# A change to a kernel

A Trainium2 kernel in Tile. Each change is traced through the code before it is run; then its result is given, and at the end why.

## The inputs

From the reference program:

~~~python
D_MODEL = 1024
BATCH = 1
SEQ = 512
DEPTH = 2
N_HEADS = 16
HEAD_DIM = 64
ATTN_WIDTH = N_HEADS * HEAD_DIM
DILATED_PATTERNS = ((128, 1), (512, 4), (2048, 16))
N_GROUPS = len(DILATED_PATTERNS)
FOX_Q_BLOCK = 128
ROT_DIM = HEAD_DIM // 4
ROPE_THETA = 500000.0
D_FF = -(-8 * D_MODEL // (3 * 256)) * 256
RMS_EPS = 1e-6
NEG_INF = -1e30
N_MIXERS = 2
N_A_LAYERS = (DEPTH + 1) // 2
N_B_LAYERS = DEPTH // 2
N_LRU = (DEPTH + 1) // 2
N_RET = DEPTH // 2
D_RNN = 3 * D_MODEL // 2
N_GATE_BLOCKS = 16
BLOCK_W = D_RNN // N_GATE_BLOCKS
CONV_W = 4
C_RG = 8.0
RET_HEADS = D_MODEL // 256
QK_HEAD = 256
V_HEAD = 2 * QK_HEAD
QK_DIM = RET_HEADS * QK_HEAD
V_DIM = RET_HEADS * V_HEAD
CHUNK = 128
ROPE_BASE = 10000.0
GN_EPS = 1e-5
_drawn_inputs = setup_inputs
def setup_inputs(seed=0):
    out = dict(first_inputs(seed))
    for name, value in second_inputs(seed + 1).items():
        if name != "x":
            out[name + "_2"] = value
    return out
def setup_inputs(seed=0):
    import zlib
    import numpy as np
    out = dict(_drawn_inputs(seed))
    spreads = {}
    factors = {'a_norm': 3.685, 'b_norm': 3.298, 'lru_b_a_2': 8.0, 'lru_b_x_2': 7.492}
    for name, (base, spread) in spreads.items():
        noise = np.random.default_rng([zlib.crc32(name.encode()), seed]).standard_normal(out[name].shape)
        drawn = base * np.exp(spread * noise) if base else spread * noise
        out[name] = __import__('jax').numpy.asarray(drawn.astype(out[name].dtype))
    for name, factor in factors.items():
        out[name] = (out[name] * factor).astype(out[name].dtype)
    return out
~~~

## The kernel

This version passes the check below. Parts that the changes do not touch are left out, as marked.

~~~python
import math
from contextlib import ExitStack, contextmanager
import numpy as np
import concourse.bass as bass
import concourse.tile as tile
from concourse import bass_isa, mybir
from concourse._compat import with_exitstack
F32 = mybir.dt.float32
F32R = mybir.dt.float32r
AF = mybir.ActivationFunctionType
ALU = mybir.AluOpType
RED = bass_isa.ReduceOp
P = 128
S = 512
HALF = S // 2
D = 1024
KC = D // P
NPAIR = 8
NF = 22
DFF = NF * P
DRNN = 1536
NCH = DRNN // P
RMS_EPS = 1e-6
GN_EPS = 1e-5
NEG = -1e30
UNIT = 1024
_PAR = {}
# ... lines 28 to 35 left out
NPAR = _npar
_CST = {}
# ... lines 38 to 44 left out
NCST = _ncst
NKEEP = 384
NUNITS = 352 + 12 + 16 + 8
PSB = {"mm": 3, "sc": 2, "pv": 2, "sm": 1}
CYCLE = ("mm", "sc", "pv", "mm", "sc", "pv", "mm")
@with_exitstack
def block_kernel(ctx: ExitStack, tc: tile.TileContext, xT, wall, par_d, cst_d, outT, rec):
    nc = tc.nc
    V, A, G, T = nc.vector, nc.scalar, nc.gpsimd, nc.tensor
    keep = ctx.enter_context(tc.tile_pool(name="keep", bufs=1))
    hp = ctx.enter_context(tc.tile_pool(name="hp", bufs=1))
    wp = ctx.enter_context(tc.tile_pool(name="wp", bufs=3))
    small = ctx.enter_context(tc.tile_pool(name="small", bufs=6))
    pp = ctx.enter_context(tc.tile_pool(name="pp", bufs=1, space=bass.MemoryType.PSUM))
    uid = [0]
    where = {}
    def nm(s):
        uid[0] += 1
        return f"{s}{uid[0]}"
    @contextmanager
    def room(name, **tags):
        with tc.tile_pool(name=name, bufs=1) as pool:
            was = {t: where.get(t) for t in tags}
            for t, n in tags.items():
                where[t] = (pool, n)
            yield
            where.update(was)
    def gen(tag, dt=F32, cols=S):
        pool, n = where[tag]
        return pool.tile([P, cols], dt, tag=tag, name=nm(tag), bufs=n)
    ctx.enter_context(room("base", x=16, t=5, c=4, n=4))
    turn = [0]
    def psum(tag="mm"):
        if tag == "any":
            turn[0] += 1
            tag = CYCLE[turn[0] % len(CYCLE)]
        return pp.tile([P, S], F32, tag=tag, name=nm("ps"), bufs=PSB[tag])
    def sm(n):
        return small.tile([P, n], F32, tag=f"sm{n}", name=nm("sm"))
    def f32(t):
        return t.bitcast(F32)
    units = {}
    wpos = [0]
    def issue(u):
        if u in units or u >= NUNITS:
            return
        raw = wp.tile([P, UNIT], F32, tag="wr", name=nm("wr"), bufs=2)
        hi = wp.tile([P, UNIT], F32R, tag="wh", name=nm("wh"))
        nc.sync.dma_start(raw, wall[u])
        A.copy(hi, raw)
        lo = wp.tile([P, UNIT], F32R, tag="wl", name=nm("wl"))
        V.tensor_tensor(lo, raw, f32(hi), ALU.subtract)
        units[u] = (hi, lo)
    def wget(spec, width=P):
        a = wpos[0]
        wpos[0] += width
        u, c = a // UNIT, a % UNIT
        assert c + width <= UNIT
        rec.append((a, width, spec))
        issue(u)
        issue(u + 1)
        hi, lo = units[u]
        return hi[:, c : c + width], lo[:, c : c + width]
    def wblk(name, k, c0, width=P):
        return wget((name, k * P, c0), width)
    def mm3(o, w, x, start, stop):
        T.matmul(o, w[0], x[0], start=start, stop=False)
        T.matmul(o, w[0], x[1], start=False, stop=False)
        T.matmul(o, w[1], x[0], start=False, stop=stop)
    def proj(name, c0, xs, tag="any", o=None, tok=None):
        first = o is None
        if first:
            o = psum(tag)
        n = len(xs)
        for k in range(n):
            w = wblk(name, k, c0)
            if tok is None:
                mm3(o, w, xs[k], k == 0, k == n - 1)
            else:
                ts_ = slice(tok * HALF, (tok + 1) * HALF)
                mm3(o[:, ts_], w, [x[:, ts_] for x in xs[k]], k == 0 and first, k == n - 1 and not first)
        return o
    cst = keep.tile([P, NKEEP], F32, tag="cst", name="cst")
    par = keep.tile([P, NPAR], F32, tag="par", name="par")
    def C(name):
        o, n = _CST[name]
        return cst[:, o : o + n]
    def pcol(name, i):
        o, _ = _PAR[name]
        return par[:, o + i : o + i + 1]
    ident, ones = C("ident"), C("ones")
    h = [hp.tile([P, S], F32, tag=f"h{k}", name=f"h{k}") for k in range(KC)]
# ... lines 137 to 140 left out
    nc.gpsimd.dma_start(cst, cst_d[:, :NKEEP])
    def load_const(name, i=0, tag="c"):
        o, _ = _CST[name]
        t = gen(tag)
        nc.gpsimd.dma_start(t, cst_d[:, o + i * S : o + (i + 1) * S])
        return t
    def split(src, gcol, tag):
        hi = gen(tag, F32R)
        lo = gen(tag, F32R)
        split_to((hi, lo), src, gcol)
        return hi, lo
    def split_to(parts, src, gcol, sl=slice(None)):
        hi, lo, src = parts[0][:, sl], parts[1][:, sl], src[:, sl]
        if gcol is None:
            A.copy(hi, src)
            V.tensor_tensor(lo, src, f32(hi), ALU.subtract)
        else:
            A.activation(hi, src, AF.Copy, scale=gcol)
            V.scalar_tensor_tensor(lo, src, gcol, f32(hi), ALU.mult, ALU.subtract)
    class SumSq:
        def __init__(self, n=S):
            self.acc, self.n = None, n
        def add(self, src, scale=None):
            sq = gen("n")[:, : self.n]
            if scale is None:
                A.activation(sq, src, AF.Square)
            else:
                A.activation(sq, src, AF.Square, scale=scale)
            if self.acc is None:
                self.acc = sq
            else:
                G.tensor_tensor(self.acc, self.acc, sq, ALU.add)
    def colsums(accs, perm=False):
        o = psum("sm")
        ls = [a[:, t * P : (t + 1) * P] for a in accs for t in range(a.shape[1] // P)]
        if perm:
            v = accs[0].rearrange("p (l c) -> p c l", c=4)
            ls += [v[:, c, :] for c in range(4)]
        for t, l in enumerate(ls):
            T.matmul(o[:, t : t + 1], l, ones[:, 0:1], start=(t == 0), stop=(t == len(ls) - 1), skip_group_check=True)
        return o[:, : len(ls)]
    def rsqrt_cols(v, n):
        s = sm(8)[:, :n]
        A.sqrt(s, v)
        r = sm(8)[:, :n]
        V.reciprocal(r, s)
        t = sm(8)[:, :n]
        V.tensor_tensor(t, r, r, ALU.mult)
        V.tensor_tensor(t, t, v, ALU.mult)
        V.tensor_scalar(t, t, -0.5, 1.5, ALU.mult, ALU.add)
        r2 = small.tile([P, 8], F32, tag="rc", name=nm("rc"))[:, :n]
        V.tensor_tensor(r2, r, t, ALU.mult)
        return r2
    def bcast(rc, rb):
        n = rb.shape[1] // P
        dg = gen("n")
        for t in range(n):
            V.tensor_scalar(dg[:, t * P : (t + 1) * P], ident, rc[:, t : t + 1], None, ALU.mult)
        o = psum("sm")
        T.matmul(o[:, : n * P], ones, dg[:, : n * P], start=True, stop=True)
        A.copy(rb, o[:, : n * P])
        return rb
    def make_r(acc, n, eps, perm=False, rb=None, tag="c"):
        o = colsums([acc], perm)
        m = o.shape[1]
        v = sm(8)[:, :m]
        V.tensor_scalar(v, o, 1.0 / n, eps, ALU.mult, ALU.add)
        rc = rsqrt_cols(v, m)
        if rb is None:
            rb = gen(tag)
        return bcast(rc, rb), rc
    xs = []
    ss = SumSq()
    for k in range(KC):
        xs.append(split(h[k], pcol("a_norm", k), "x"))
        ss.add(h[k])
    rb, rc = make_r(ss.acc, D, RMS_EPS, perm=True)
    rotc, rots = load_const("rotc"), load_const("rots")
    V.tensor_tensor(rotc, rotc, rb, ALU.mult)
    V.tensor_tensor(rots, rots, rb, ALU.mult)
    shuf = [8 + i for i in range(8)] + list(range(8)) + list(range(16, 32))
    def pv_(t):
        return t.rearrange("p (l c) -> p c l", c=4)
    def cv_(t):
        return t.rearrange("p (c l) -> p c l", c=4)
    def rot_evac(o, permuted):
        a, b = gen("t"), gen("t")
        V.tensor_tensor(a, o, rotc, ALU.mult)
        V.stream_shuffle(b, o, shuf)
        G.tensor_tensor(b, b, rots, ALU.mult)
        q = gen("q")
        if permuted:
            V.tensor_tensor(cv_(q), pv_(a), pv_(b), ALU.add)
        else:
            V.tensor_tensor(q, a, b, ALU.add)
        return q
    def v_tile(tag, n, ws, order, rcol):
        vt = gen(tag, cols=4 * n * 192)
        v4 = vt.rearrange("p (t q x) -> p t q x", t=4, x=192)
        for t in range(4):
            G.memset(v4[:, t, :, 64:128], 1.0)
        po = [psum(), psum()]
        for k in range(KC):
            w = wget((ws, k), 256)
            for t in range(4):
                l = [(pv_(x)[:, t, :] if order else x[:, t * P : (t + 1) * P]) for x in xs[k]]
                mm3(po[t // 2][:, (t % 2) * 256 : (t % 2 + 1) * 256], l, w, k == 0 and t % 2 == 0, k == KC - 1 and t % 2 == 1)
        for t in range(4):
            src = po[t // 2][:, (t % 2) * 256 : (t % 2 + 1) * 256].rearrange("p (q e d) -> p q e d", q=n, e=2)
            dst = v4[:, t].rearrange("p q (e d) -> p q e d", e=3)[:, :, 0:3:2, :]
            A.activation(dst, src, AF.Copy, scale=rcol(t))
        return v4
    def finish(pvps):
        rd, ov = gen("u"), gen("u")
        A.copy(rd[0:64], pvps[0][64:128])
        A.copy(rd[64:128], pvps[1][0:64])
        V.reciprocal(rd, rd)
        V.tensor_tensor(ov[0:64], pvps[0][0:64], rd[0:64], ALU.mult)
        V.tensor_tensor(ov[64:128], pvps[1][64:128], rd[64:128], ALU.mult)
        return ov
    def resid(m, o, gname, ss, xs):
        V.tensor_tensor(h[m], o, h[m], ALU.add)
        if xs is not None:
            xs.append(split(h[m], pcol(gname, m), "x"))
            ss.add(h[m])
    def out_part(name, ys, k0, k1, gname=None, ss=None, xs=None):
        for m in range(KC):
            o = psum()
            for k in range(k0, k1):
                mm3(o, wblk(name, k, m * P), ys[k], k == k0, k == k1 - 1)
            resid(m, o, gname, ss, xs)
    room1 = room("p1", o=10, q=12, v0=2, v1=2, s=2, u=5, mk=1)
    room1.__enter__()
    mk = gen("mk", cols=640)
    mo_ = _CST["mask0"][0]
    nc.gpsimd.dma_start(mk, cst_d[:, mo_ : mo_ + 640])
    mask0, mask1, mask2 = mk[:, :384], mk[:, 384:512], mk[:, 512:640]
    ovT = []
    v0 = None
    W4 = (64, 64, 64, 32)
    for p in range(NPAIR):
        qk = []
        for g in (1, 2, 0):
            q = rot_evac(proj("a_w_in", g * 3072 + p * P, xs, "mm"), True)
            k = rot_evac(proj("a_w_in", g * 3072 + 1024 + p * P, xs, "mm"), g > 0)
            qk.append((q, k))
        qk = [qk[2], qk[0], qk[1]]
        ps_ = []
        for hh in range(2):
            r = slice(64 * hh, 64 * hh + 64)
            s = gen("s", cols=1920)
            s1, s2, sa, sb = s[:, 0:512], s[:, 512:1024], s[:, 1024:1536], s[:, 1536:1920]
            for g, dst, mk in ((1, s1, mask1), (2, s2, mask2)):
                o = psum("sc")
                q, k = qk[g]
                for c in range(4):
                    cs = slice(c * P, (c + 1) * P)
# ... lines 298 to 322 left out
            sv = s[:, 0:1024].rearrange("p (g x) -> p g x", g=2)
            V.tensor_tensor(sv, sv, mb.unsqueeze(1).to_broadcast([P, 2, S]), ALU.subtract)
            mbv = cv_(mb)
            for j in range(4):
                V.tensor_tensor(sj[j], sj[j], mbv[:, :, 32 * j : 32 * j + W4[j]], ALU.subtract)
            A.activation(s[:, :1920], s[:, :1920], AF.Exp)
            ps_.append((s1, s2, sj))
        v1 = v_tile("v1", 2, ("v12", p), True, lambda t: rc[:, 4 + t : 5 + t])
        if p % 2 == 0:
            v0 = v_tile("v0", 2, ("v0", p), False, lambda t: rc[:, t : t + 1])
        pvps = []
        for hh in range(2):
            s1, s2, sj = ps_[hh]
            vs_ = slice(64 * hh, 64 * hh + 128)
            pvp = psum("pv")
            for g, src in ((1, s1), (2, s2)):
                for c in range(4):
                    cs = slice(c * P, (c + 1) * P)
                    T.matmul(pvp[:, cs], v1[:, c, g - 1, vs_], src[:, cs], start=(g == 1 and c == 0), stop=False, skip_group_check=True)
            pvv = cv_(pvp)
            for j in range(4):
                T.matmul(pvv[:, :, 32 * j : 32 * j + W4[j]], v0[:, j, p % 2, vs_], sj[j], start=False, stop=(j == 3), skip_group_check=True)
            pvps.append(pvp)
        ov = finish(pvps)
        hi, lo = gen("o", F32R), gen("o", F32R)
        A.copy(pv_(hi), cv_(ov))
        V.tensor_tensor(pv_(lo), cv_(ov), pv_(f32(hi)), ALU.subtract)
        ovT.append((hi, lo))
        if p == 4:
            out_part("a_w_out", ovT, 0, 4)
    out_part("a_w_out", ovT, 4, 6)
    ss0, nxs = SumSq(), []
    out_part("a_w_out", ovT, 6, 8, "ffn0", ss0, nxs)
    xs = nxs
    room1.__exit__(None, None, None)
    def ffn(i, ss, xs, after):
        rb, _ = make_r(ss.acc, D, RMS_EPS)
        with room(f"f{i}", a=28):
            for half in range(2):
                act = []
                for f in range(half * 11, half * 11 + 11):
                    og = proj(f"gu{i}", f * P, xs)
                    gs = gen("t")
                    V.tensor_tensor(gs, og, rb, ALU.mult)
                    A.activation(gs, gs, AF.Silu)
                    ou = proj(f"gu{i}", DFF + f * P, xs)
                    us = gen("t")
                    V.tensor_tensor(us, ou, rb, ALU.mult)
                    V.tensor_tensor(us, us, gs, ALU.mult)
                    act.append(split(us, None, "a"))
                for m in range(KC):
                    o = psum("any")
                    for k in range(11):
                        mm3(o, wblk(f"down{i}", half * 11 + k, m * P), act[k], k == 0, k == 10)
                    V.tensor_tensor(h[m], o, h[m], ALU.add)
                    if half == 1:
                        after(m)
    ss, nxs = SumSq(), []
    def after0(m):
        nxs.append(split(h[m], pcol("b_norm", m), "x"))
        ss.add(h[m])
    ffn(0, ss0, xs, after0)
    xs = nxs
    rb, rc = make_r(ss.acc, D, RMS_EPS)
    rb8 = gen("c")
    V.tensor_scalar(rb8, rb, 0.125, None, ALU.mult)
    zps = psum("sc")
    wz = wget(("z",), P)
    wpos[0] += UNIT - P
    for k in range(KC):
        cs = slice(16 * k, 16 * k + 16)
        mm3(zps[:16, :], [w[:, cs] for w in wz], xs[k], k == 0, k == KC - 1)
    z16 = gen("t")[:16]
    A.copy(z16, zps[:16])
    zt = psum("sc")
    for t in range(4):
        T.transpose(zt[:, 16 * t : 16 * t + 16], z16[:, t * P : (t + 1) * P], ident[:16, :16])
    z = sm(64)
    b_f = par[:, _PAR["b_f"][0] : _PAR["b_f"][0] + 16]
    for t in range(4):
        cs = slice(16 * t, 16 * t + 16)
        V.scalar_tensor_tensor(z[:, cs], zt[:, cs], rc[:, t : t + 1], b_f, ALU.mult, ALU.add)
    def log1p_exp_negabs(z, u, w, t):
# ... lines 406 to 420 left out
    V.tensor_tensor(nlf, nlf, z, ALU.subtract)
    cps = psum("sc")
    for t in range(4):
        cs = slice(16 * t, 16 * t + 16)
        for u in range(t + 1):
            T.matmul(cps[:, cs], C("tri") if u == t else ones, nlf[:, 16 * u : 16 * u + 16], start=(t == 0 and u == 0),
                     stop=(t == 3 and u == 3), skip_group_check=True)
    ncol = keep.tile([P, 64], F32, tag="ncol", name="ncol")
    V.tensor_copy(ncol, cps[:, :64])
    room2 = room("p2", o=12, q=8, v0=2, s=3, u=6, fm=1)
    room2.__enter__()
    foxmask = load_const("foxmask", tag="fm")
    ovT = []
    JO = (0, 512, 896, 1152, 1280)
    for p in range(NPAIR):
        q, k = gen("q"), gen("q")
        V.tensor_tensor(q, proj("b_w_in", p * P, xs, "mm"), rb8, ALU.mult)
        V.tensor_tensor(k, proj("b_w_in", 1024 + p * P, xs, "mm"), rb, ALU.mult)
        ps_ = []
        for hh in range(2):
            r = slice(64 * hh, 64 * hh + 64)
            hd = 2 * p + hh
            s = gen("s", cols=1280)
            sj = [s[:, JO[j] : JO[j + 1]] for j in range(4)]
# ... lines 445 to 460 left out
            for j in range(4):
                V.tensor_tensor(sj[j], sj[j], mb[:, j * P :], ALU.subtract)
            A.activation(s, s, AF.Exp)
            ps_.append(sj)
        if p % 2 == 0:
            v0 = v_tile("v0", 2, ("vb", p), False, lambda t: rc[:, t : t + 1])
        pvps = []
        for hh in range(2):
            sj = ps_[hh]
            pvp = psum("pv")
            for j in range(4):
                T.matmul(pvp[:, j * P :], v0[:, j, p % 2, 64 * hh : 64 * hh + 128], sj[j], start=(j == 0), stop=(j == 3), skip_group_check=True)
            pvps.append(pvp)
        ovT.append(split(finish(pvps), None, "o"))
        if p == 5:
            out_part("b_w_out", ovT, 0, 5)
    out_part("b_w_out", ovT, 5, 6)
    ss1, nxs = SumSq(), []
    out_part("b_w_out", ovT, 6, 8, "ffn1", ss1, nxs)
    xs = nxs
    room2.__exit__(None, None, None)
    fin = keep.tile([P, 16], F32, tag="fin", name="fin")
    gF, gF0 = fin[:, 0:8], fin[:, 8:16]
    o1, o2 = _PAR["final"][0], _PAR["pre0"][0]
    V.tensor_copy(gF, par[:, o1 : o1 + 8])
    V.tensor_tensor(gF0, par[:, o1 : o1 + 8], par[:, o2 : o2 + 8], ALU.mult)
    ss, ss2, nxs = SumSq(), SumSq(), []
    def after1(m):
        nxs.append(split(h[m], gF0[:, m : m + 1], "x"))
        ss.add(h[m])
        ss2.add(h[m], gF[:, m : m + 1])
    ffn(1, ss1, xs, after1)
    xs = nxs
    co = colsums([ss.acc, ss2.acc])
    v = sm(8)
    V.tensor_scalar(v, co[:, :8], 1.0 / D, None, ALU.mult)
    v1 = sm(8)[:, :4]
    V.tensor_scalar(v1, v[:, :4], RMS_EPS, None, ALU.add)
    r1 = rsqrt_cols(v1, 4)
    v2 = sm(8)[:, :4]
    V.tensor_tensor(v2, r1, r1, ALU.mult)
    V.tensor_tensor(v2, v2, v[:, 4:8], ALU.mult)
    V.tensor_scalar(v2, v2, RMS_EPS, None, ALU.add)
    r2 = rsqrt_cols(v2, 4)
    V.tensor_tensor(r2, r2, r1, ALU.mult)
    r12 = bcast(r2, gen("c"))
    r1b = bcast(r1, gen("c"))
    for m in range(KC):
        V.scalar_tensor_tensor(h[m], h[m], gF[:, m : m + 1], r1b, ALU.mult, ALU.mult)
    lo_ = _PAR["lam"][0]
    lam = par[:, lo_ : lo_ + 12]
    c8 = keep.tile([P, 12], F32, tag="c8", name="c8")
    nc8 = keep.tile([P, 12], F32, tag="nc8", name="nc8")
# ... lines 514 to 518 left out
    V.tensor_scalar(nc8, c8, -1.0, None, ALU.mult)
    xb = [None] * NCH
    xsp = [None] * NCH
    hs = [None] * NCH
    def lru_x(j):
        o = proj("lru_in", j * P, xs)
        t = gen("t")
        V.tensor_tensor(t, o, r12, ALU.mult)
        y = gen("y")
        V.tensor_scalar(y, t, pcol("conv_w", 36 + j), pcol("conv_b", j), ALU.mult, ALU.add)
        for i in (1, 2, 3):
            V.scalar_tensor_tensor(y[:, i:], t[:, : S - i], pcol("conv_w", (3 - i) * 12 + j), y[:, i:], ALU.mult, ALU.add)
        xb[j] = y
        xsp[j] = split(y, None, "xs")
    WIN = ((0, 1), (0, 1, 2), (1, 2))
    def lru_gates(q):
        rs, is_ = [], []
        for g, bias in (("wa", "b_a"), ("wx", "b_x")):
            for a in range(3):
                o = psum("any")
                for n, b in enumerate(WIN[a]):
                    mm3(o, wget((g, 3 * q + b, 3 * q + a)), xsp[3 * q + b], n == 0, n == len(WIN[a]) - 1)
                t = gen("ri")
                A.activation(t, o, AF.Sigmoid, bias=pcol(bias, 3 * q + a))
                (rs if g == "wa" else is_).append(t)
        for a in range(3):
            j = 3 * q + a
            V.tensor_tensor(is_[a], is_[a], xb[j], ALU.mult)
        als, ths = [], []
        for a in range(3):
            j = 3 * q + a
            al, th = gen("ri"), gen("ri")
            A.activation(al, rs[a], AF.Exp, scale=nc8[:, j : j + 1])
            A.activation(th, rs[a], AF.Tanh, scale=c8[:, j : j + 1])
            a2 = rs[a]
            A.activation(a2, al, AF.Square)
            V.scalar_tensor_tensor(th, a2, 1.0, th, ALU.add, ALU.mult)
            als.append(al)
            ths.append(th)
        for a in range(3):
            A.sqrt(ths[a], ths[a])
        for a in range(3):
            V.tensor_tensor(ths[a], ths[a], is_[a], ALU.mult)
            t = gen("hs")
            V.tensor_tensor_scan(t, als[a], ths[a], 0.0, ALU.mult, ALU.add)
            hs[3 * q + a] = t
    room3 = room("p3", hs=12)
    room3.__enter__()
    with room("p3a", y=7, xs=12, ri=14):
        for q in range(5):
            if q < 4:
                for j in range(3 * q, 3 * q + 3):
                    lru_x(j)
            if q > 0:
                lru_gates(q - 1)
    room3b = room("p3b", ys=24, os=8)
    room3b.__enter__()
    ys = []
    for j in range(NCH):
        o = proj("lru_in", DRNN + j * P, xs)
        t = gen("t")
        V.tensor_tensor(t, o, r12, ALU.mult)
        A.activation(t, t, AF.Silu)
        V.tensor_tensor(t, t, hs[j], ALU.mult)
        ys.append(split(t, None, "ys"))
    def post_proj(name, ys, tag, tok, os):
        ss = SumSq(HALF)
        ts_ = slice(tok * HALF, (tok + 1) * HALF)
        for m in range(KC):
            o = psum("any")
            n = len(ys)
            for k in range(n):
                mm3(o[:, :HALF], wblk(name, k, m * P), [y[:, ts_] for y in ys[k]], k == 0, k == n - 1)
            if tok == 0:
                os.append(gen(tag))
            A.copy(os[m][:, ts_], o[:, :HALF])
            ss.add(os[m][:, ts_])
        rb = gen("n")[:, :HALF]
        make_r(ss.acc, D, RMS_EPS, rb=rb)
        return rb
    os, xs = [], []
    rb, rcs = gen("c"), []
    for tok in range(2):
        ts_ = slice(tok * HALF, (tok + 1) * HALF)
        rp = post_proj("lru_out", ys, "os", tok, os)
        ss = SumSq(HALF)
        for m in range(KC):
            V.scalar_tensor_tensor(os[m][:, ts_], os[m][:, ts_], pcol("post0", m), rp, ALU.mult, ALU.mult)
            V.tensor_tensor(h[m][:, ts_], h[m][:, ts_], os[m][:, ts_], ALU.add)
            if tok == 0:
                xs.append((gen("x", F32R), gen("x", F32R)))
            split_to(xs[m], h[m], pcol("pre1", m), ts_)
            ss.add(h[m][:, ts_])
        _, rc = make_r(ss.acc, D, RMS_EPS, rb=rb[:, ts_])
        rcs += [rc[:, 0:1], rc[:, 1:2]]
    room3b.__exit__(None, None, None)
    room3.__exit__(None, None, None)
    cosr, sinr = load_const("cos"), load_const("sin")
    V.tensor_tensor(cosr, cosr, rb, ALU.mult)
    V.tensor_tensor(sinr, sinr, rb, ALU.mult)
    def rot_half(o1, o2):
        a, b = gen("t"), gen("t")
        V.tensor_tensor(a, o1, cosr, ALU.mult)
        V.tensor_tensor(b, o1, sinr, ALU.mult)
        c, d = gen("t"), gen("t")
        V.tensor_tensor(c, o2, sinr, ALU.mult)
        V.tensor_tensor(d, o2, cosr, ALU.mult)
        G.tensor_tensor(a, a, c, ALU.subtract)
        G.tensor_tensor(d, d, b, ALU.add)
        return split(a, None, "q"), split(d, None, "q")
    def v_part(hd, vps, ts_):
        for kk in range(KC):
            w = wblk("ret_in", kk, 2048 + hd * 512, 512)
            for t in ts_:
                l = [x[:, t * P : (t + 1) * P] for x in xs[kk]]
                mm3(vps[t], l, w, kk == 0, kk == KC - 1)
    room4 = room("p4", y1=16)
    room4.__enter__()
    room4a = room("p4a", q=11, v=9, sc=8, dec=1)
    room4a.__enter__()
    y1 = []
    for hd in range(4):
        cq = (hd * 256, hd * 256 + P, 1024 + hd * 256, 1024 + hd * 256 + P)
        vps = [None] * 4
        if hd == 0:
            vps[0], vps[1] = psum("pv"), psum("pv")
            v_part(hd, vps, (0, 1))
            qo = [psum(x) for x in ("mm", "mm", "mm", "sc")]
            for tok in range(2):
                for i, c in enumerate(cq):
                    for k in range(KC):
                        sl = slice(tok * HALF, (tok + 1) * HALF)
                        mm3(qo[i][:, sl], wblk("ret_in", k, c), [x[:, sl] for x in xs[k]], k == 0 and tok == 0, k == KC - 1 and tok == 1)
            qs, ks = rot_half(qo[0], qo[1]), rot_half(qo[2], qo[3])
            vps[2], vps[3] = psum("mm"), psum("sc")
            v_part(hd, vps, (2, 3))
        else:
            qs = rot_half(proj("ret_in", cq[0], xs, "mm"), proj("ret_in", cq[1], xs, "mm"))
            ks = rot_half(proj("ret_in", cq[2], xs, "mm"), proj("ret_in", cq[3], xs, "mm"))
            vps = [psum(x) for x in ("mm", "mm", "mm", "sc")]
            v_part(hd, vps, range(4))
        vs = [split(vps[t], rcs[t], "v") for t in range(4)]
        dec = load_const("decay", hd, "dec")
        sc = []
        for j in range(4):
            n = S - P * j
            o = psum("sc")
            for c in range(2):
                mm3(o[:, :n], [x[:, j * P : (j + 1) * P] for x in ks[c]], [x[:, j * P :] for x in qs[c]], c == 0, c == 1)
            t = gen("t")
            V.tensor_tensor(t[:, :n], o[:, :n], dec[:, :n], ALU.mult)
            hi, lo = gen("sc", F32R), gen("sc", F32R)
            A.copy(hi[:, :n], t[:, :n])
            V.tensor_tensor(lo[:, :n], t[:, :n], f32(hi)[:, :n], ALU.subtract)
            sc.append((hi[:, :n], lo[:, :n]))
        os = []
        for e in range(4):
            o = psum("pv")
            for j in range(4):
                mm3(o[:, j * P :], [x[:, e * P : (e + 1) * P] for x in vs[j]], sc[j], j == 0, j == 3)
            t = gen("y1")
            A.copy(t, o)
            os.append(t)
        acc = gen("n")
        G.tensor_tensor(acc, os[0], os[1], ALU.add)
        G.tensor_tensor(acc, acc, os[2], ALU.add)
        V.tensor_tensor(acc, acc, os[3], ALU.add)
        mo = psum("sm")
        T.matmul(mo, ones, acc, start=True, stop=True)
        ss = SumSq()
        for e in range(4):
            V.scalar_tensor_tensor(os[e], mo, -1.0 / 512, os[e], ALU.mult, ALU.add)
            ss.add(os[e])
        gb, _ = make_r(ss.acc, 512, GN_EPS, tag="n")
        for e in range(4):
            V.tensor_tensor(os[e], os[e], gb, ALU.mult)
            y1.append(os[e])
    room4a.__exit__(None, None, None)
    room4b = room("p4b", ys=32)
    room4b.__enter__()
    ys = []
    for i in range(16):
        o = proj("ret_in", 4096 + i * P, xs)
        t = gen("t")
        V.tensor_tensor(t, o, rb, ALU.mult)
        A.activation(t, t, AF.Silu)
        V.tensor_tensor(t, t, y1[i], ALU.mult)
        ys.append(split(t, None, "ys"))
    os = []
    for tok in range(2):
        ts_ = slice(tok * HALF, (tok + 1) * HALF)
        rp = post_proj("ret_out", ys, "y1", tok, os)
        for m in range(KC):
            V.scalar_tensor_tensor(os[m][:, ts_], os[m][:, ts_], pcol("post1", m), rp, ALU.mult, ALU.mult)
            V.tensor_tensor(os[m][:, ts_], os[m][:, ts_], h[m][:, ts_], ALU.add)
            (nc.sync if m % 2 else nc.scalar).dma_start(outT[m * P : (m + 1) * P, ts_], os[m][:, ts_])
    room4b.__exit__(None, None, None)
    room4.__exit__(None, None, None)
    assert (wpos[0] + UNIT - 1) // UNIT == NUNITS, wpos[0] / UNIT
def _constants():
    f = np.float32
    out = np.zeros((P, NCST), f)
    def put(name, a):
        o, n = _CST[name]
        out[:, o : o + n] = a
# ... lines 724 to 741 left out
    rc, rs = np.ones((64, S), f), np.zeros((64, S), f)
# ... lines 743 to 752 left out
    dec = []
    for hd in range(4):
# ... lines 755 to 773 left out
        elif spec[0] in ("wa", "wx"):
# ... lines 775 to 790 left out
def _pack_params(i):
    out = np.zeros((P, NPAR), np.float32)
    def put(name, v):
        o, n = _PAR[name]
        out[:, o : o + n] = np.asarray(v).reshape(n, P).T
# ... lines 796 to 811 left out
def kernel(**inputs):
# ... lines 813 to 815 left out
    W = {
# ... lines 817 to 825 left out
    def din(name, shape):
        return nc.dram_tensor(name, shape, F32, kind="ExternalInput").ap()
# ... lines 828 to 831 left out
    outT = nc.dram_tensor("out_0_dram", (D, S), F32, kind="ExternalOutput").ap()
# ... lines 833 to 845 left out
~~~

## The check

Each version is built for the chip and then run in the instruction-level simulator with its race detector on. The run must end, and the outputs must be finite and agree with the reference within bounds. A version can fail by a data race, a semaphore race, a deadlock, NaN or inf, wrong values, a read of memory that it has not written, or a refusal by the build. The simulator fills memory that was never written with NaN and refuses most reads of bytes that still belong to an earlier tile. Tile gives a tile its slot at its first write; tiles of one tag take their slots in the order in which the code first writes them, while other ready work may be reordered; a deadlock over slots is found when the kernel is built. The race detector takes semaphore waits and drains, with what follows from them, as order. Queue order serves between TensorE's matmuls and transposes, except in the row-tile case below; on another engine it does not order a compute instruction's write after an earlier compute instruction's read, whatever the distance. It also counts as data races, when nothing orders them, two engines on one PSUM bank and 32-partition quadrant, reads included; two matmuls from different row tiles of one tiling mode into one bank and quadrant; and two Pool instructions in which different Q7 cores both read or both write the same 16 partitions, the cores being counted from each operand's start partition. A wait on an engine's compute instruction covers its earlier compute instructions. Most reads of SBUF or PSUM bytes last written under another tensor's name are refused, padding included.

## Change 1, to the kernel above

~~~diff
--- before.py
+++ after.py
@@ -103,6 +103,7 @@
         rec.append((a, width, spec))
         issue(u)
         issue(u + 1)
+        issue(u + 2)
         hi, lo = units[u]
         return hi[:, c : c + width], lo[:, c : c + width]
     def wblk(name, k, c0, width=P):
@@ -200,24 +201,30 @@
         T.matmul(o[:, : n * P], ones, dg[:, : n * P], start=True, stop=True)
         A.copy(rb, o[:, : n * P])
         return rb
-    def make_r(acc, n, eps, perm=False, rb=None, tag="c"):
-        o = colsums([acc], perm)
-        m = o.shape[1]
-        v = sm(8)[:, :m]
-        V.tensor_scalar(v, o, 1.0 / n, eps, ALU.mult, ALU.add)
-        rc = rsqrt_cols(v, m)
-        if rb is None:
-            rb = gen(tag)
-        return bcast(rc, rb), rc
+    class Factor:
+        def __init__(self, acc, n, eps, perm=False, rb=None, tag="c"):
+            self.args = acc, n, eps, perm
+            self.rb, self.tag = rb, tag
+        def one(self):
+            acc, n, eps, perm = self.args
+            o = colsums([acc], perm)
+            m = o.shape[1]
+            v = sm(8)[:, :m]
+            V.tensor_scalar(v, o, 1.0 / n, eps, ALU.mult, ALU.add)
+            self.rc = rsqrt_cols(v, m)
+            return self
+        def two(self):
+            if self.rb is None:
+                self.rb = gen(self.tag)
+            bcast(self.rc, self.rb)
+            return self
     xs = []
     ss = SumSq()
     for k in range(KC):
         xs.append(split(h[k], pcol("a_norm", k), "x"))
         ss.add(h[k])
-    rb, rc = make_r(ss.acc, D, RMS_EPS, perm=True)
+    fac = Factor(ss.acc, D, RMS_EPS, perm=True)
     rotc, rots = load_const("rotc"), load_const("rots")
-    V.tensor_tensor(rotc, rotc, rb, ALU.mult)
-    V.tensor_tensor(rots, rots, rb, ALU.mult)
     shuf = [8 + i for i in range(8)] + list(range(8)) + list(range(16, 32))
     def pv_(t):
         return t.rearrange("p (l c) -> p c l", c=4)
@@ -269,7 +276,7 @@
             for k in range(k0, k1):
                 mm3(o, wblk(name, k, m * P), ys[k], k == k0, k == k1 - 1)
             resid(m, o, gname, ss, xs)
-    room1 = room("p1", o=10, q=12, v0=2, v1=2, s=2, u=5, mk=1)
+    room1 = room("p1", o=12, q=10, v0=2, v1=2, s=2, u=5, mk=1)
     room1.__enter__()
     mk = gen("mk", cols=640)
     mo_ = _CST["mask0"][0]
@@ -278,13 +285,20 @@
     ovT = []
     v0 = None
     W4 = (64, 64, 64, 32)
-    for p in range(NPAIR):
-        qk = []
+    def qk_proj(p):
+        out = {}
         for g in (1, 2, 0):
-            q = rot_evac(proj("a_w_in", g * 3072 + p * P, xs, "mm"), True)
-            k = rot_evac(proj("a_w_in", g * 3072 + 1024 + p * P, xs, "mm"), g > 0)
-            qk.append((q, k))
-        qk = [qk[2], qk[0], qk[1]]
+            q = proj("a_w_in", g * 3072 + p * P, xs, "mm")
+            if p == 0 and g == 1:
+                fac.one()
+            k = proj("a_w_in", g * 3072 + 1024 + p * P, xs, "mm")
+            if p == 0 and g == 1:
+                fac.two()
+                V.tensor_tensor(rotc, rotc, fac.rb, ALU.mult)
+                V.tensor_tensor(rots, rots, fac.rb, ALU.mult)
+            out[g] = rot_evac(q, True), rot_evac(k, g > 0)
+        return out
+    def scores(qk):
         ps_ = []
         for hh in range(2):
             r = slice(64 * hh, 64 * hh + 64)
@@ -327,9 +341,8 @@
                 V.tensor_tensor(sj[j], sj[j], mbv[:, :, 32 * j : 32 * j + W4[j]], ALU.subtract)
             A.activation(s[:, :1920], s[:, :1920], AF.Exp)
             ps_.append((s1, s2, sj))
-        v1 = v_tile("v1", 2, ("v12", p), True, lambda t: rc[:, 4 + t : 5 + t])
-        if p % 2 == 0:
-            v0 = v_tile("v0", 2, ("v0", p), False, lambda t: rc[:, t : t + 1])
+        return ps_
+    def weigh(p, ps_, v0, v1):
         pvps = []
         for hh in range(2):
             s1, s2, sj = ps_[hh]
@@ -348,25 +361,39 @@
         A.copy(pv_(hi), cv_(ov))
         V.tensor_tensor(pv_(lo), cv_(ov), pv_(f32(hi)), ALU.subtract)
         ovT.append((hi, lo))
-        if p == 4:
+    todo = None
+    for p in range(NPAIR):
+        qk = qk_proj(p)
+        if todo:
+            weigh(*todo)
+        if p == 5:
             out_part("a_w_out", ovT, 0, 4)
+        ps_ = scores(qk)
+        v1 = v_tile("v1", 2, ("v12", p), True, lambda t: fac.rc[:, 4 + t : 5 + t])
+        if p % 2 == 0:
+            v0 = v_tile("v0", 2, ("v0", p), False, lambda t: fac.rc[:, t : t + 1])
+        todo = p, ps_, v0, v1
     out_part("a_w_out", ovT, 4, 6)
+    weigh(*todo)
     ss0, nxs = SumSq(), []
     out_part("a_w_out", ovT, 6, 8, "ffn0", ss0, nxs)
     xs = nxs
     room1.__exit__(None, None, None)
     def ffn(i, ss, xs, after):
-        rb, _ = make_r(ss.acc, D, RMS_EPS)
+        fac = Factor(ss.acc, D, RMS_EPS)
         with room(f"f{i}", a=28):
             for half in range(2):
                 act = []
                 for f in range(half * 11, half * 11 + 11):
                     og = proj(f"gu{i}", f * P, xs)
-                    gs = gen("t")
+                    if f == 0:
+                        fac.one()
+                    ou = proj(f"gu{i}", DFF + f * P, xs)
+                    if f == 0:
+                        rb = fac.two().rb
+                    gs, us = gen("t"), gen("t")
                     V.tensor_tensor(gs, og, rb, ALU.mult)
                     A.activation(gs, gs, AF.Silu)
-                    ou = proj(f"gu{i}", DFF + f * P, xs)
-                    us = gen("t")
                     V.tensor_tensor(us, ou, rb, ALU.mult)
                     V.tensor_tensor(us, us, gs, ALU.mult)
                     act.append(split(us, None, "a"))
@@ -383,15 +410,15 @@
         ss.add(h[m])
     ffn(0, ss0, xs, after0)
     xs = nxs
-    rb, rc = make_r(ss.acc, D, RMS_EPS)
-    rb8 = gen("c")
-    V.tensor_scalar(rb8, rb, 0.125, None, ALU.mult)
     zps = psum("sc")
     wz = wget(("z",), P)
     wpos[0] += UNIT - P
     for k in range(KC):
         cs = slice(16 * k, 16 * k + 16)
         mm3(zps[:16, :], [w[:, cs] for w in wz], xs[k], k == 0, k == KC - 1)
+    qk0 = proj("b_w_in", 0, xs, "mm"), proj("b_w_in", 1024, xs, "mm")
+    fac = Factor(ss.acc, D, RMS_EPS).one()
+    rc = fac.rc
     z16 = gen("t")[:16]
     A.copy(z16, zps[:16])
     zt = psum("sc")
@@ -427,15 +454,21 @@
                      stop=(t == 3 and u == 3), skip_group_check=True)
     ncol = keep.tile([P, 64], F32, tag="ncol", name="ncol")
     V.tensor_copy(ncol, cps[:, :64])
-    room2 = room("p2", o=12, q=8, v0=2, s=3, u=6, fm=1)
+    rb = fac.two().rb
+    rb8 = gen("c")
+    V.tensor_scalar(rb8, rb, 0.125, None, ALU.mult)
+    room2 = room("p2", o=12, q=5, v0=2, s=6, u=6, fm=1)
     room2.__enter__()
     foxmask = load_const("foxmask", tag="fm")
     ovT = []
     JO = (0, 512, 896, 1152, 1280)
-    for p in range(NPAIR):
+    def fox_qk(p):
+        qo, ko = qk0 if p == 0 else (proj("b_w_in", p * P, xs, "mm"), proj("b_w_in", 1024 + p * P, xs, "mm"))
         q, k = gen("q"), gen("q")
-        V.tensor_tensor(q, proj("b_w_in", p * P, xs, "mm"), rb8, ALU.mult)
-        V.tensor_tensor(k, proj("b_w_in", 1024 + p * P, xs, "mm"), rb, ALU.mult)
+        V.tensor_tensor(q, qo, rb8, ALU.mult)
+        V.tensor_tensor(k, ko, rb, ALU.mult)
+        return q, k
+    def fox_scores(p, q, k):
         ps_ = []
         for hh in range(2):
             r = slice(64 * hh, 64 * hh + 64)
@@ -462,8 +495,8 @@
                 V.tensor_tensor(sj[j], sj[j], mb[:, j * P :], ALU.subtract)
             A.activation(s, s, AF.Exp)
             ps_.append(sj)
-        if p % 2 == 0:
-            v0 = v_tile("v0", 2, ("vb", p), False, lambda t: rc[:, t : t + 1])
+        return ps_
+    def fox_weigh(p, ps_, v0):
         pvps = []
         for hh in range(2):
             sj = ps_[hh]
@@ -472,9 +505,20 @@
                 T.matmul(pvp[:, j * P :], v0[:, j, p % 2, 64 * hh : 64 * hh + 128], sj[j], start=(j == 0), stop=(j == 3), skip_group_check=True)
             pvps.append(pvp)
         ovT.append(split(finish(pvps), None, "o"))
-        if p == 5:
-            out_part("b_w_out", ovT, 0, 5)
-    out_part("b_w_out", ovT, 5, 6)
+    todo = []
+    for p in range(NPAIR):
+        qk = fox_qk(p)
+        if len(todo) == 2:
+            fox_weigh(*todo.pop(0))
+        if p == 7:
+            out_part("b_w_out", ovT, 0, 4)
+        ps_ = fox_scores(p, *qk)
+        if p % 2 == 0:
+            v0 = v_tile("v0", 2, ("vb", p), False, lambda t: rc[:, t : t + 1])
+        todo.append((p, ps_, v0))
+    fox_weigh(*todo[0])
+    out_part("b_w_out", ovT, 4, 6)
+    fox_weigh(*todo[1])
     ss1, nxs = SumSq(), []
     out_part("b_w_out", ovT, 6, 8, "ffn1", ss1, nxs)
     xs = nxs
@@ -491,6 +535,7 @@
         ss2.add(h[m], gF[:, m : m + 1])
     ffn(1, ss1, xs, after1)
     xs = nxs
+    lru_o = [proj("lru_in", 0, xs)]
     co = colsums([ss.acc, ss2.acc])
     v = sm(8)
     V.tensor_scalar(v, co[:, :8], 1.0 / D, None, ALU.mult)
@@ -503,6 +548,7 @@
     V.tensor_scalar(v2, v2, RMS_EPS, None, ALU.add)
     r2 = rsqrt_cols(v2, 4)
     V.tensor_tensor(r2, r2, r1, ALU.mult)
+    lru_o.append(proj("lru_in", P, xs))
     r12 = bcast(r2, gen("c"))
     r1b = bcast(r1, gen("c"))
     for m in range(KC):
@@ -521,7 +567,7 @@
     xsp = [None] * NCH
     hs = [None] * NCH
     def lru_x(j):
-        o = proj("lru_in", j * P, xs)
+        o = lru_o[j] if j < 2 else proj("lru_in", j * P, xs)
         t = gen("t")
         V.tensor_tensor(t, o, r12, ALU.mult)
         y = gen("y")
@@ -543,7 +589,7 @@
                 (rs if g == "wa" else is_).append(t)
         for a in range(3):
             j = 3 * q + a
-            V.tensor_tensor(is_[a], is_[a], xb[j], ALU.mult)
+            G.tensor_tensor(is_[a], is_[a], xb[j], ALU.mult)
         als, ths = [], []
         for a in range(3):
             j = 3 * q + a
@@ -564,14 +610,14 @@
             hs[3 * q + a] = t
     room3 = room("p3", hs=12)
     room3.__enter__()
-    with room("p3a", y=7, xs=12, ri=14):
+    with room("p3a", y=6, xs=12, ri=12):
         for q in range(5):
             if q < 4:
                 for j in range(3 * q, 3 * q + 3):
                     lru_x(j)
             if q > 0:
                 lru_gates(q - 1)
-    room3b = room("p3b", ys=24, os=8)
+    room3b = room("p3b", ys=24)
     room3b.__enter__()
     ys = []
     for j in range(NCH):
@@ -579,38 +625,46 @@
         t = gen("t")
         V.tensor_tensor(t, o, r12, ALU.mult)
         A.activation(t, t, AF.Silu)
-        V.tensor_tensor(t, t, hs[j], ALU.mult)
+        G.tensor_tensor(t, t, hs[j], ALU.mult)
         ys.append(split(t, None, "ys"))
-    def post_proj(name, ys, tag, tok, os):
+    def post_proj(name, ys, tok, new, mid):
         ss = SumSq(HALF)
         ts_ = slice(tok * HALF, (tok + 1) * HALF)
+        os = []
         for m in range(KC):
+            if m == 2:
+                mid()
             o = psum("any")
             n = len(ys)
             for k in range(n):
                 mm3(o[:, :HALF], wblk(name, k, m * P), [y[:, ts_] for y in ys[k]], k == 0, k == n - 1)
-            if tok == 0:
-                os.append(gen(tag))
-            A.copy(os[m][:, ts_], o[:, :HALF])
-            ss.add(os[m][:, ts_])
-        rb = gen("n")[:, :HALF]
-        make_r(ss.acc, D, RMS_EPS, rb=rb)
-        return rb
-    os, xs = [], []
+            os.append(new())
+            A.copy(os[m], o[:, :HALF])
+            ss.add(os[m])
+        return os, Factor(ss.acc, D, RMS_EPS, rb=gen("n")[:, :HALF])
+    xs = []
     rb, rcs = gen("c"), []
-    for tok in range(2):
+    def lru_resid(tok, os, fac):
         ts_ = slice(tok * HALF, (tok + 1) * HALF)
-        rp = post_proj("lru_out", ys, "os", tok, os)
+        rp = fac.one().two().rb
         ss = SumSq(HALF)
         for m in range(KC):
-            V.scalar_tensor_tensor(os[m][:, ts_], os[m][:, ts_], pcol("post0", m), rp, ALU.mult, ALU.mult)
-            V.tensor_tensor(h[m][:, ts_], h[m][:, ts_], os[m][:, ts_], ALU.add)
+            V.scalar_tensor_tensor(os[m], os[m], pcol("post0", m), rp, ALU.mult, ALU.mult)
+            V.tensor_tensor(h[m][:, ts_], h[m][:, ts_], os[m], ALU.add)
             if tok == 0:
                 xs.append((gen("x", F32R), gen("x", F32R)))
             split_to(xs[m], h[m], pcol("pre1", m), ts_)
             ss.add(h[m][:, ts_])
-        _, rc = make_r(ss.acc, D, RMS_EPS, rb=rb[:, ts_])
-        rcs += [rc[:, 0:1], rc[:, 1:2]]
+        f = Factor(ss.acc, D, RMS_EPS, rb=rb[:, ts_]).one().two()
+        rcs.extend([f.rc[:, 0:1], f.rc[:, 1:2]])
+    pair = []
+    def new_os():
+        if not pair:
+            t = gen("t")
+            pair.extend((t[:, :HALF], t[:, HALF:]))
+        return pair.pop(0)
+    first = post_proj("lru_out", ys, 0, new_os, lambda: None)
+    second = post_proj("lru_out", ys, 1, new_os, lambda: lru_resid(0, *first))
     room3b.__exit__(None, None, None)
     room3.__exit__(None, None, None)
     cosr, sinr = load_const("cos"), load_const("sin")
@@ -637,28 +691,26 @@
     room4a = room("p4a", q=11, v=9, sc=8, dec=1)
     room4a.__enter__()
     y1 = []
-    for hd in range(4):
+    vs, dec = [None] * 4, None
+    def ret_v(hd, vps, ts_):
+        v_part(hd, vps, ts_)
+        for t in ts_:
+            vs[t] = split(vps[t], rcs[t], "v")
+    def ret_qk(hd):
         cq = (hd * 256, hd * 256 + P, 1024 + hd * 256, 1024 + hd * 256 + P)
-        vps = [None] * 4
-        if hd == 0:
-            vps[0], vps[1] = psum("pv"), psum("pv")
-            v_part(hd, vps, (0, 1))
-            qo = [psum(x) for x in ("mm", "mm", "mm", "sc")]
-            for tok in range(2):
-                for i, c in enumerate(cq):
-                    for k in range(KC):
-                        sl = slice(tok * HALF, (tok + 1) * HALF)
-                        mm3(qo[i][:, sl], wblk("ret_in", k, c), [x[:, sl] for x in xs[k]], k == 0 and tok == 0, k == KC - 1 and tok == 1)
-            qs, ks = rot_half(qo[0], qo[1]), rot_half(qo[2], qo[3])
-            vps[2], vps[3] = psum("mm"), psum("sc")
-            v_part(hd, vps, (2, 3))
-        else:
-            qs = rot_half(proj("ret_in", cq[0], xs, "mm"), proj("ret_in", cq[1], xs, "mm"))
-            ks = rot_half(proj("ret_in", cq[2], xs, "mm"), proj("ret_in", cq[3], xs, "mm"))
-            vps = [psum(x) for x in ("mm", "mm", "mm", "sc")]
-            v_part(hd, vps, range(4))
-        vs = [split(vps[t], rcs[t], "v") for t in range(4)]
-        dec = load_const("decay", hd, "dec")
+        if hd > 0:
+            q = rot_half(proj("ret_in", cq[0], xs, "mm"), proj("ret_in", cq[1], xs, "mm"))
+            return q, rot_half(proj("ret_in", cq[2], xs, "mm"), proj("ret_in", cq[3], xs, "mm"))
+        ret_v(0, [psum("pv"), psum("pv")], (0, 1))
+        lru_resid(1, *second)
+        qo = [psum(x) for x in ("mm", "mm", "mm", "sc")]
+        for tok in range(2):
+            sl = slice(tok * HALF, (tok + 1) * HALF)
+            for i, c in enumerate(cq):
+                for k in range(KC):
+                    mm3(qo[i][:, sl], wblk("ret_in", k, c), [x[:, sl] for x in xs[k]], k == 0 and tok == 0, k == KC - 1 and tok == 1)
+        return rot_half(qo[0], qo[1]), rot_half(qo[2], qo[3])
+    def ret_scores(qs, ks, dec):
         sc = []
         for j in range(4):
             n = S - P * j
@@ -667,10 +719,11 @@
                 mm3(o[:, :n], [x[:, j * P : (j + 1) * P] for x in ks[c]], [x[:, j * P :] for x in qs[c]], c == 0, c == 1)
             t = gen("t")
             V.tensor_tensor(t[:, :n], o[:, :n], dec[:, :n], ALU.mult)
-            hi, lo = gen("sc", F32R), gen("sc", F32R)
-            A.copy(hi[:, :n], t[:, :n])
-            V.tensor_tensor(lo[:, :n], t[:, :n], f32(hi)[:, :n], ALU.subtract)
-            sc.append((hi[:, :n], lo[:, :n]))
+            parts = gen("sc", F32R), gen("sc", F32R)
+            split_to(parts, t, None, slice(0, n))
+            sc.append([x[:, :n] for x in parts])
+        return sc
+    def ret_out(sc):
         os = []
         for e in range(4):
             o = psum("pv")
@@ -681,37 +734,71 @@
             os.append(t)
         acc = gen("n")
         G.tensor_tensor(acc, os[0], os[1], ALU.add)
-        G.tensor_tensor(acc, acc, os[2], ALU.add)
+        V.tensor_tensor(acc, acc, os[2], ALU.add)
         V.tensor_tensor(acc, acc, os[3], ALU.add)
+        return os, acc
+    def ret_mean(os, acc):
         mo = psum("sm")
         T.matmul(mo, ones, acc, start=True, stop=True)
         ss = SumSq()
         for e in range(4):
             V.scalar_tensor_tensor(os[e], mo, -1.0 / 512, os[e], ALU.mult, ALU.add)
             ss.add(os[e])
-        gb, _ = make_r(ss.acc, 512, GN_EPS, tag="n")
+        return Factor(ss.acc, 512, GN_EPS, tag="n")
+    def ret_norm(os, f):
+        gb = f.two().rb
         for e in range(4):
             V.tensor_tensor(os[e], os[e], gb, ALU.mult)
-            y1.append(os[e])
+        y1.extend(os)
+    sc = None
+    for hd in range(5):
+        if hd < 4:
+            qs, ks = ret_qk(hd)
+            dec = load_const("decay", hd, "dec")
+        if hd > 0:
+            os, acc = ret_out(sc)
+        if hd < 4:
+            if hd == 0:
+                ret_v(0, [None, None, psum("mm"), psum("sc")], (2, 3))
+            else:
+                vps = [psum(x) for x in ("mm", "mm", "mm", "sc")]
+                v_part(hd, vps, range(4))
+                f = ret_mean(os, acc)
+                for t in range(4):
+                    vs[t] = split(vps[t], rcs[t], "v")
+                f.one()
+            sc = ret_scores(qs, ks, dec)
+            if hd > 0:
+                ret_norm(os, f)
     room4a.__exit__(None, None, None)
     room4b = room("p4b", ys=32)
     room4b.__enter__()
+    f = None
     ys = []
     for i in range(16):
         o = proj("ret_in", 4096 + i * P, xs)
+        if i == 0:
+            f = ret_mean(os, acc)
+        elif i == 1:
+            f.one()
+        elif i == 2:
+            ret_norm(os, f)
         t = gen("t")
         V.tensor_tensor(t, o, rb, ALU.mult)
         A.activation(t, t, AF.Silu)
-        V.tensor_tensor(t, t, y1[i], ALU.mult)
+        G.tensor_tensor(t, t, y1[i], ALU.mult)
         ys.append(split(t, None, "ys"))
-    os = []
-    for tok in range(2):
+    def put(tok, os, fac):
         ts_ = slice(tok * HALF, (tok + 1) * HALF)
-        rp = post_proj("ret_out", ys, "y1", tok, os)
+        rp = fac.one().two().rb
         for m in range(KC):
-            V.scalar_tensor_tensor(os[m][:, ts_], os[m][:, ts_], pcol("post1", m), rp, ALU.mult, ALU.mult)
-            V.tensor_tensor(os[m][:, ts_], os[m][:, ts_], h[m][:, ts_], ALU.add)
-            (nc.sync if m % 2 else nc.scalar).dma_start(outT[m * P : (m + 1) * P, ts_], os[m][:, ts_])
+            V.scalar_tensor_tensor(os[m], os[m], pcol("post1", m), rp, ALU.mult, ALU.mult)
+            V.tensor_tensor(os[m], os[m], h[m][:, ts_], ALU.add)
+            (nc.sync if m % 2 else nc.scalar).dma_start(outT[m * P : (m + 1) * P, ts_], os[m])
+    new_os = lambda: gen("y1")[:, :HALF]
+    first = post_proj("ret_out", ys, 0, new_os, lambda: None)
+    second = post_proj("ret_out", ys, 1, new_os, lambda: put(0, *first))
+    put(1, *second)
     room4b.__exit__(None, None, None)
     room4.__exit__(None, None, None)
     assert (wpos[0] + UNIT - 1) // UNIT == NUNITS, wpos[0] / UNIT
~~~

### Trace

1. The hunks, in order:
 - `wget`: adds `issue(u + 2)`; touches tags wr (2 slots), wh (3), wl (3).
 - `make_r` becomes `Factor` with `one()` (colsums, rsqrt) and `two()` (bcast); tags sm, n, c, rc.
 - Phase a: `rotc`/`rots` scaled later, inside `qk_proj`; room p1 has o=12, q=10; the loop splits into `qk_proj`, `scores`, `weigh`, with `weigh` one pair late.
 - `ffn`: factor spread around the first gate and up projections.
 - Phase b start: `qk0` projected early, `fac.one()`, then `fac.two()` after `ncol`; room p2 has q=5, s=6; `fox_weigh` runs two pairs late.
 - LRU: `lru_o` takes two early projections; several products move to GpSimd; p3a has y=6, ri=12; tag os is removed.
 - `post_proj` returns tiles and a `Factor`; `lru_resid(0)` runs inside the second `post_proj`, `lru_resid(1)` inside `ret_qk(0)`.
 - Retention: split into `ret_v`, `ret_qk`, `ret_scores`, `ret_out`, `ret_mean`, `ret_norm`, one head late.
 - Output: `put`, with half tiles in tag y1.

2. Weight prefetch. At the first `wget` of unit u the tiles of u, u+1 and u+2 are wanted, and wh/wl hold three. Unit u+2 takes the slot of u-1, whose matmuls were all written earlier in the code. `wz` is used before the next unit's first `wget`. At the tail, `u >= NUNITS` returns.

3. Stream length and alignment. Does reordering break `assert c + width <= UNIT` or the closing `assert`? A `proj` over 8 blocks is one unit, and `v_tile` is 8·256, two units. Phase-b output parts were 5+1+2 units and are now 4+2+2. LRU input and gate blocks are all 128 wide, the gates making 4·14 = 56 blocks, seven units. `lru_out` is 2·96 blocks, 24 units, so the 512-wide blocks of `v_part` still begin aligned. The totals are unchanged.

4. Phase a slots. `weigh(p-1)` comes before `scores(p)` and `v_tile`, so s=2, v0=2 and v1=2 hold. Tag o: at p=5, after `weigh(4)`, ten tiles are live of twelve, then four pairs retire. `qk_proj` makes six q tiles per pair, under ten. In mm, q and k hold two of three banks while `fac.one()` and `fac.two()` use sm. `fac.rc` exists before `v_tile` reads it. Tag c: rotc, rots and `fac.rb`, three of four.

5. Space: p1 exchanges two o tiles for two q tiles of equal size, growth zero. p2 is 24+10+12+30+12+2 = 90 KiB against p1's 24+20+12+12+15+10+2.5 = 95.5 KiB, so p1 remains the larger of the two.

6. Phase b. `qk0` holds two mm banks while zps, zt and cps use sc and the factor uses sm. s: at most two pairs' tiles pending or being made, four, under six. v0: pair 1 still holds v0 of pair 0 when p=2 makes another, two of two. o: at p=7 after `fox_weigh(5)`, six pairs make twelve of twelve, then `out_part(..., 0, 4)` releases eight. `rb` and `rb8` are written before `fox_qk(0)` reads them.

7. FFN and LRU. `rb` in `ffn` is set at f=0 before its first read. `lru_o` holds two CYCLE banks while sm serves `co`, r12 and r1b. y: three old plus three new is six; xs is twelve; ri is 3+3+6 = twelve. The GpSimd operands `is_`, `xb`, `t`, `hs` and `y1` all lie in SBUF; PSUM, which the Trainium skill says GpSimd cannot touch (the PSUM page), is not among them.

8. `post_proj` with tag t (5 slots). The first pass packs eight halves into four t tiles. The second pass writes m=0 and m=1 into a fifth, then `mid()` runs `lru_resid(0, *first)`, which frees the four. Three more follow, so five suffice. Tag n at the peak in `mid()`: second's accumulator, `rp`, the residual's accumulator and one square, four of four. No cycle appears.

9. Tag c after LRU: `rb, rcs = gen("c"), []`. Its only writers are `f = Factor(ss.acc, D, RMS_EPS, rb=rb[:, ts_]).one().two()` in `lru_resid`: tok 0 fills columns 0..255, tok 1 fills 256..511. When does tok 1 run relative to each reader? Tok 0 runs in `mid` of the second `post_proj`. Tok 1 runs at `lru_resid(1, *second)`, inside `ret_qk(0)`, called from `for hd in range(5)`.

10. The readers of `rb`. One hunk ends with the context line `cosr, sinr = load_const("cos"), load_const("sin")`, old line 579+38-1 = 616. The next begins at old line 637, `room4a = room(...)`. Old lines 617 to 636 are untouched: the two multiplies, `rot_half` (10 lines), `v_part` (6 lines) and the two room4 lines, exactly 20. So `V.tensor_tensor(cosr, cosr, rb, ALU.mult)` and `V.tensor_tensor(sinr, sinr, rb, ALU.mult)` stay directly after the loads.

11. Both multiplies read all 512 columns of `rb`. At that place in the code only `lru_resid(0)` has been traced, so columns 256..511 have no write under this tile. The old code wrote both halves in `for tok in range(2)` beforehand. Could the scheduler place tok 1's `A.copy(rb, ...)` first? It is a later write to bytes that an earlier instruction reads, so dependency tracking orders it after the read.

12. What lies in those columns? The c slots served earlier tiles (rotc, rots, several `rb`s, r12, r1b), so they hold another tile's bytes, or NaN if never used. Under the stated check either is refused as a read. Nothing repairs the value later: `rot_half` uses cosr and sinr without another multiply.

13. Does token order elsewhere protect itself? `ret_v(0, ..., (0, 1))` reads only `xs` columns 0..255, written by tok 0, and `rcs[0]`, `rcs[1]`. The tok-1 matmuls of `qo` and `ret_v(..., (2, 3))` follow `lru_resid(1)`. The silu loop's `rb` read is much later. Only the two table multiplies are out of place.

14. Retention and output slots. `ret_out` reads the old `vs` before the new splits (v=9, eight live), and sc=8 is consumed before `ret_scores`. vps take three mm and one sc, and the splits free them before the scores. y1: sixteen tiles end in the silu loop; then 8+2 halves' tiles precede `put(0, ...)`. No slot deadlock is found that would stop the build ahead of step 11.

15. Forecast: the build should finish, the run should get through attention, the FFNs and the LRU, and then be refused at the `cosr` multiply, because columns 256..511 of `rb` belong to no write of that tile. This is certain on every schedule, since the only filling write comes later in the code. NaN or wrong values would be second to that refusal.

Verdict before the run: it reads memory that it has not written, or goes out of bounds (chance of passing: 3 in 100).

### Result

The version read memory that it had not written, or went out of bounds.

~~~text
RuntimeError: Attempt to read data for sbuf tensor c2144_12895 (id: 1693) accessed memory that's potentially conflicting with
  - c1123_7170 (line 74, id: 893)
~~~

## Trying a fix

Steps 9 to 12 found it. The refused `c2144_12895` fits `rb`, whose columns 256..511 still belong to `c1123_7170`. The two table multiplies must follow `lru_resid(1, *second)` and precede `rot_half`; moving them there keeps the late residual.

~~~diff
--- before.py
+++ after.py
@@ -669,6 +669,4 @@
     room3.__exit__(None, None, None)
     cosr, sinr = load_const("cos"), load_const("sin")
-    V.tensor_tensor(cosr, cosr, rb, ALU.mult)
-    V.tensor_tensor(sinr, sinr, rb, ALU.mult)
     def rot_half(o1, o2):
         a, b = gen("t"), gen("t")
@@ -704,4 +702,6 @@
         ret_v(0, [psum("pv"), psum("pv")], (0, 1))
         lru_resid(1, *second)
+        V.tensor_tensor(cosr, cosr, rb, ALU.mult)
+        V.tensor_tensor(sinr, sinr, rb, ALU.mult)
         qo = [psum(x) for x in ("mm", "mm", "mm", "sc")]
         for tok in range(2):
~~~

Both halves of `rb` are then written before either multiply, which runs once, in the path of head 0, ahead of every `rot_half`. No tile is added: tag c holds `rb`, `cosr` and `sinr`, three of four, and tag t keeps four of five slots until the late residual ends. The retention and output code after the refusal has not run yet, so a hidden fault there is the main risk; the slot counts give none. Chance of passing: 90 in 100.

The patched version passed the check.

The run confirms that the two table multiplies were the fault, and that the retention and output code behind the refusal passes too; the patched version was not run on a chip. The patch cures the fault and gives up no part of the change, since both multiplies need the late half of `rb` anyway. Any place outside the `qo` loops, after `lru_resid(1, *second)` and before `return rot_half(qo[0], qo[1]), rot_half(qo[2], qo[3])` would serve as well.

## Why change 1 failed

The rule is the stated check's: most reads of SBUF or PSUM bytes last written under another tensor's name are refused, as this one was. Before the change, `for tok in range(2)` filled both halves of `rb` ahead of the multiplies, so a read of all 512 columns was safe there. By the code a chip would be harmed (not run): the rotary tables for tokens 256..511 would be scaled by stale data, and nothing rescales them later.

The trace in hindsight. The cause is the one forecast. Steps 9 to 11 decided it: the only writers of `rb`, the two calls of `lru_resid`, and the hunk-header count showing that the span between the hunks, 617 to 636, holds exactly 20 lines (2+10+6+2), the multiplies among them. Step 12 foresaw the refusal over an earlier tile of tag `c`. The result settles step 14's doubt for the build: the kernel was built and the simulator reached a `c` read, so no slot deadlock stopped it. Step 13's claim that only the two multiplies were misplaced is borne out by the patched version, which moves nothing else and passes.

To carry over. When a write that fills a tile in parts is split and its last part is moved later, list every reader of the tile, including unchanged lines between diff hunks, and check that each still follows the writes of all the bytes that it reads.
